# A change to a kernel

A Trainium2 kernel in Tile. Each change is traced through the code before it is run; then its result is given, and at the end why.

## The inputs

From the reference program:

~~~python
D_MODEL = 1024
BATCH = 1
SEQ = 1024
DEPTH = 1
DEC_BATCH = 8
DEC_SEQ = 1
PAST_LEN = 8192
PAGE_SIZE = 128
D_LRU = D_MODEL // 2
D_S5 = D_MODEL - D_LRU
D_MIX = D_LRU + D_S5
LRU_HEADS = 8
LRU_HEAD_DIM = D_LRU // LRU_HEADS
CONV_W = 4
LRU_C = 8.0
S5_GROUP = 16
S5_GROUPS = D_S5 // S5_GROUP
S5_STATE = 64
D_FF = int(math.ceil(8 * D_MODEL / 3 / 256)) * 256
EPS = 1e-6
DT_MIN = 1e-3
DT_MAX = 1e-1
kernel_name = 'hymba_rglru_s5_adaln_decode_step'
F32 = jnp.float32
_first_inputs = setup_inputs
_narrow_inputs = setup_inputs
~~~

The reference program's inputs, by name, type and shape:

~~~text
x_prompt: float32 [1, 1024, 1024]
x_sample: float32 [8, 1, 1024]
state_conv: float32 [1, 8, 3, 512]
state_lru: float32 [1, 8, 512]
state_s5_re: float32 [1, 8, 32, 64]
state_s5_im: float32 [1, 8, 32, 64]
c_prompt: float32 [1, 1024]
c_sample: float32 [8, 1024]
ada_w: float32 [1, 1024, 6144]
ada_b: float32 [1, 6144]
norm1_g: float32 [1, 1024]
w_in: float32 [1, 1024, 1536]
conv_w: float32 [1, 4, 512]
conv_b: float32 [1, 512]
lru_wa: float32 [1, 8, 64, 64]
lru_ba: float32 [1, 512]
lru_wx: float32 [1, 8, 64, 64]
lru_bx: float32 [1, 512]
lru_lambda: float32 [1, 512]
s5_lambda_re: float32 [1, 32, 64]
s5_lambda_im: float32 [1, 32, 64]
s5_log_dt: float32 [1, 32]
s5_b_re: float32 [1, 32, 64, 16]
s5_b_im: float32 [1, 32, 64, 16]
s5_c_re: float32 [1, 32, 16, 64]
s5_c_im: float32 [1, 32, 16, 64]
s5_d: float32 [1, 512]
s5_w_glu: float32 [1, 512, 1024]
g_lru_out: float32 [1, 512]
g_s5_out: float32 [1, 512]
w_out: float32 [1, 1024, 1024]
norm2_g: float32 [1, 1024]
ffn_w_gate: float32 [1, 1024, 2816]
ffn_w_up: float32 [1, 1024, 2816]
ffn_w_down: float32 [1, 2816, 1024]
final_norm_g: float32 [1024]
~~~

## The kernel

This version passes the check below. Parts that the changes do not touch are left out, as marked.

~~~python
import math
from contextlib import ExitStack
import concourse.bass as bass
import concourse.tile as tile
from concourse import mybir
from concourse.masks import make_identity
from concourse._compat import with_exitstack
F32 = mybir.dt.float32
F32R = mybir.dt.float32r
I32 = mybir.dt.int32
AF = mybir.ActivationFunctionType
ALU = mybir.AluOpType
ENG = mybir.EngineType
PSUM = bass.MemoryType.PSUM
DRAM = bass.MemoryType.DRAM
P = 128
T = 1024
NS = 8
TT = T + NS
TX = TT + 10
NC = 3
CW = TT // NC
D = 1024
DK = D // P
FF = 2816
NFF = FF // P
GROUPS = (6, 6, 6, 4)
LAST = ((0, 388), (388, 388), (776, 256))
EPS = 1e-6
MAGIC = 1.5 * 2.0 ** 23
# ... lines 31 to 36 left out
PI_SAFE = 3.1415925
PACK = [
# ... lines 39 to 46 left out
PACK_W = _o
@with_exitstack
def body(ctx, tc, a, o):
    nc = tc.nc
    V, S, G, PE = nc.vector, nc.scalar, nc.gpsimd, nc.tensor
    ctx.enter_context(tc.manual_schedule(engines={ENG.PE}))
    cp = ctx.enter_context(tc.tile_pool(name="cp", bufs=1))
    wp = ctx.enter_context(tc.tile_pool(name="wp", bufs=2))
    fp = ctx.enter_context(tc.tile_pool(name="fp", bufs=24))
    pm = ctx.enter_context(tc.tile_pool(name="pm", bufs=5, space=PSUM))
    psm = ctx.enter_context(tc.tile_pool(name="psm", bufs=2, space=PSUM))
    pad = ctx.enter_context(tc.tile_pool(name="pad", bufs=1, space=PSUM))
    dr = ctx.enter_context(tc.tile_pool(name="dr", bufs=1, space=DRAM))
    def tt(out, x, y, op, e=None):
        (e or V).tensor_tensor(out=out, in0=x, in1=y, op=op)
    def mul(out, x, y, e=None):
        tt(out, x, y, ALU.mult, e)
    def add(out, x, y, e=None):
        tt(out, x, y, ALU.add, e)
    def sub(out, x, y, e=None):
        tt(out, x, y, ALU.subtract, e)
    def ts(out, x, s1, op0, s2=None, op1=None):
        if op1 is None:
            V.tensor_scalar(out=out, in0=x, scalar1=s1, scalar2=None, op0=op0)
        else:
            V.tensor_scalar(out=out, in0=x, scalar1=s1, scalar2=s2, op0=op0, op1=op1)
    def stt(out, x, s, op0, y, op1):
        V.scalar_tensor_tensor(out=out, in0=x, scalar=s, in1=y, op0=op0, op1=op1)
    def f(name, w=TX, dt=F32):
        return fp.tile([P, w], dt, tag="F", name=name, padded_shape=[P, TX])
    def small(name):
        return psm.tile([P, 512], F32, tag="sm", name=name)
    def split(hi, lo, src, e=None):
        S.activation(hi, src, AF.Copy)
        tt(lo, src, hi.bitcast(F32), ALU.subtract, e)
    ident = cp.tile([P, P], F32, name="ident")
    make_identity(nc, ident)
    ones = cp.tile([P, P], F32, name="ones")
    G.memset(ones, 1.0)
    epst = cp.tile([P, 1], F32, name="epst")
    G.memset(epst, EPS)
    hpit = cp.tile([P, 1], F32, name="hpit")
    G.memset(hpit, math.pi / 2)
    sct = cp.tile([P, DK, 32], F32, name="sct")
    G.memset(sct, 0.0)
    pk = cp.tile([P, PACK_W], F32, name="pk")
    ct = cp.tile([P, DK, 9], F32, name="ct")
    def par(name):
        s, w = PACK_AT[name]
        return pk[:, s:s + w]
    s5ctx = ExitStack()
    ad = s5ctx.enter_context(tc.tile_pool(name="ad", bufs=2))
    def load_raw(src, name, n=1024):
        wf = wp.tile([P, n], F32, tag="wf", bufs=2, name=f"wf_{name}")
        nc.sync.dma_start(out=wf, in_=src)
        return wf
    def split_w(wf, name, n=1024, pool=None, tags=("wh", "wl"), e=None):
        q = pool or wp
        wh = q.tile([P, n], F32R, tag=tags[0], name=f"wh_{name}")
        wl = q.tile([P, n], F32R, tag=tags[1], name=f"wl_{name}")
        split(wh, wl, wf, e)
        return wh, wl
    def load_w(src, name, n=1024, pool=None, tags=("wh", "wl"), e=None):
        return split_w(load_raw(src, name, n), name, n, pool, tags, e)
    def mm3(ps, w, x, first, last):
        (wh, wl), (xh, xl) = w, x
        PE.matmul(ps, lhsT=wh, rhs=xh, start=first, stop=False)
        PE.matmul(ps, lhsT=wh, rhs=xl, start=False, stop=False)
        PE.matmul(ps, lhsT=wl, rhs=xh, start=False, stop=last)
    def cols(pair, c):
        return tuple(t[:, c * CW:(c + 1) * CW] for t in pair)
    def wcols(pair, k):
        return tuple(t[:, k * P:(k + 1) * P] for t in pair)
    def acc_bank(name, w=CW):
        return pm.tile([P, 512], F32, tag="mm", name=name)[:, 0:w]
    def project(w, xin, nk, c, name, cut=True):
        b = acc_bank(f"{name}_{c}")
        for k in range(nk):
            mm3(b, wcols(w, k), cols(xin[k], c) if cut else xin[k], k == 0, k == nk - 1)
        return b
    hpool = []
    def h_(name, w=TT, dt=F32):
        return hpool[0].tile([P, w], dt, tag="H", name=name)
    def chunk(name, w=CW):
        return hpool[0].tile([P, w], F32, tag="C", bufs=8, name=name)
    def rstd_sums(ss, n, name, w=CW, alloc=None):
        k = -(-w // P)
        pc = small(f"pc_{name}")
        for i in range(k):
            s = min(i * P, w - P)
            for t in ss:
                PE.matmul(pc[:, i:i + 1], lhsT=t[:, s:s + P], rhs=ones[:, 0:1], start=t is ss[0], stop=t is ss[-1])
        r = cp.tile([P, 9], F32, tag="rstd", bufs=2, name=f"rs_{name}")
        S.activation(r[:, 0:k], pc[:, 0:k], AF.Sqrt, bias=epst, scale=1.0 / n)
        V.reciprocal(r[:, 0:k], r[:, 0:k])
        dgs = []
        for c in range(0, k, 3):
            m = min(3, k - c)
            dg = (alloc or chunk)(f"dg_{name}{c}", 3 * P).rearrange("p (a b) -> p a b", a=3)[:, 0:m]
            tt(dg, ident.unsqueeze(1).to_broadcast([P, m, P]), r[:, c:c + m].unsqueeze(2).to_broadcast([P, m, P]),
               ALU.mult)
            dgs.append(dg)
        return dgs
    def rstd_spread(dgs, name, dst, w=CW):
        k = -(-w // P)
        for c in range(0, k, 3):
            m = min(3, k - c)
            e = min(w, (c + m) * P) - c * P
            pb = small(f"pb_{name}{c}")
            for i in range(m):
                l = min(P, e - i * P)
                PE.matmul(pb[:, i * P:i * P + l], lhsT=ones, rhs=dgs[c // 3][:, i, P - l:], start=True, stop=True)
            S.activation(dst[:, c * P:c * P + e], pb[:, 0:e], AF.Copy)
    mod = cp.tile([P, 6, DK, 9], F32, name="mod")
    shf = cp.tile([P, DK, 10], F32, name="shf")
    G.memset(shf, 0.0)
    adab = par("ada_b").rearrange("p (a d) -> p a d", a=6)
    def ada_load(part, i, alloc):
        w = []
        for pc in range(2):
            wf = alloc(f"ad{part}_{i}_{pc}").rearrange("p (a b) -> p a b", a=4)
            nc.sync.dma_start(out=wf, in_=a["ada"][4 * part + i, :, 4 * pc:4 * pc + 4])
            w.append(wf)
        return w
    def ada_dot(w, name):
        pa = pad.tile([P, 512], F32, tag="pa", name=f"pa_{name}")
        for pc in range(2):
            for st in range(4):
                PE.matmul(pa[32 * st:32 * st + 32, 0:256], lhsT=sct[:, 4 * pc + st], rhs=w[pc][:, st],
                          start=pc == 0, stop=pc == 1, tile_position=(0, 32 * st))
        sb = ad.tile([P, 256], F32, tag="adas", bufs=1, name=f"adas_{name}")
        S.activation(sb, pa[:, 0:256], AF.Copy)
        return sb, pa[:, 256:288]
    def ada_sum(sb, pt):
        for i in range(2):
            PE.matmul(pt[:, i * 16:i * 16 + 9], lhsT=sb[:, i * P:(i + 1) * P], rhs=sel[:, 0:9], start=True, stop=True)
    def ada_out(sb, pt, part, i):
        ada_sum(sb, pt)
        d = slice(2 * i, 2 * i + 2)
        dst = mod[:, part, d] if part else shf[:, d, 0:9]
        tt(dst, pt[:, 0:32].rearrange("p (a b) -> p a b", a=2)[:, :, 0:9],
           adab[:, part, d].unsqueeze(2).to_broadcast([P, 2, 9]), ALU.add)
    opening = ExitStack()
    opening.enter_context(tc.manual_schedule(engines={ENG.SP, ENG.Activation, ENG.DVE, ENG.Pool}))
    sp = s5ctx.enter_context(tc.tile_pool(name="sp", bufs=1))
    ebctx = ExitStack()
    eb = ebctx.enter_context(tc.tile_pool(name="eb", bufs=1))
    xs, s_raw, w_raw, sh_raw = [], [], [], []
    def load_x(d):
        xs.append(f(f"x{d}"))
        nc.sync.dma_start(out=xs[d][:, 0:TT], in_=a["xt"][d])
    def load_scale(i):
        s_raw.append(ada_load(1, i, lambda n: f(n, 1024)))
    def load_shift(i):
        pool, tag, n = (ad, "ad", 2) if i in (0, 3) else (eb, "es", 3)
        sh_raw.append(ada_load(0, i, lambda name: pool.tile([P, 1024], F32, tag=tag, bufs=n, name=name)))
    def load_w01(m):
        w_raw.append(eb.tile([P, 1024], F32, tag="w01", bufs=2, name=f"w01_{m}"))
        nc.sync.dma_start(out=w_raw[m], in_=a["w_in"][m])
# ... lines 206 to 226 left out
    sel = cp.tile([P, 16], F32, name="sel")
    add(sel, ident[:, 0:16], ident[:, 32:48])
    add(sel, sel, ident[:, 64:80])
    add(sel, sel, ident[:, 96:112])
    A0, B0, B1, B2 = 24, 12, 20, 12
    tctx = ExitStack()
    tp = tctx.enter_context(tc.tile_pool(name="tp", bufs=10))
    tmpc = [0]
    def tmp(w, dt=F32):
        tmpc[0] += 1
        return (cp if w == 4 else tp).tile([P, w], dt, tag=f"tmp{w}", bufs=10 if w <= 16 else 4, name=f"tmp{w}_{tmpc[0]}")
# ... lines 238 to 260 left out
        t1, t2, t3, t4 = tmp(w), tmp(w), tmp(w), tmp(w)
# ... lines 262 to 275 left out
    dt_ = cp.tile([P, 16], F32, name="dt_")
    mag = cp.tile([P, 16], F32, name="mag")
    rot = cp.tile([P, 2, 8, 16], F32, name="rot")
    apw = cp.tile([P, 2, 16, 9], F32, name="apw")
    apr = cp.tile([P, 2, 16, 8], F32, name="apr")
    fr, fi = cp.tile([P, 16], F32, name="fr"), cp.tile([P, 16], F32, name="fi")
    mag8 = cp.tile([P, 16], F32, name="mag8")
    cl = cp.tile([P, 4], F32, name="cl")
    ncl = cp.tile([P, 4], F32, name="ncl")
    lr, li = par("lr"), par("li")
    rc, rs = rot[:, 0].rearrange("p k q -> p (k q)"), rot[:, 1].rearrange("p k q -> p (k q)")
    x1 = cp.tile([P, 16], F32, name="x1_")
# ... lines 288 to 318 left out
        S.activation(rc, ra, AF.Sin, bias=hpit, scale=-1.0)
# ... lines 320 to 324 left out
        n1, n2 = tmp(128), tmp(128)
# ... lines 326 to 386 left out
    def lru_decay_scale():
        lam = par("lam")
        l1, l2, z, s2, q = tmp(4), tmp(4), tmp(4), tmp(4), tmp(4)
        stt(l1, lam, -1.0, ALU.mult, lam, ALU.min)
        yield
        yield from acc_exp(z, l1, 4)
        ts(l2, z, 2.0, ALU.add)
        yield
        V.reciprocal(l2, l2)
        yield
        mul(z, z, l2)
        yield
        mul(s2, z, z)
        yield
        ts(q, s2, 1.0 / 19, ALU.mult)
        yield
        for k in (17, 15, 13, 11, 9, 7, 5, 3):
            stt(q, q, 1.0 / k, ALU.add, s2, ALU.mult)
            yield
        stt(q, q, 1.0, ALU.add, z, ALU.mult)
        yield
        ts(l1, lam, 0.0, ALU.min, 8.0, ALU.mult)
        yield
        stt(cl, q, -16.0, ALU.mult, l1, ALU.add)
        yield
        ts(ncl, cl, -1.0, ALU.mult)
        yield
    g1 = cp.tile([P, DK, 9], F32, name="g1")
    n1b = cp.tile([P, DK], F32, name="n1b")
    stt(n1b, adab[:, 1], 1.0, ALU.add, par("n1"), ALU.mult)
    bias = cp.tile([P, 12, 9], F32, name="bias")
    hn, sqs = [], []
    ORDER = (2, 0, 1)
    kk = CW // 8
    def in_cols(pair, c):
        return tuple(t[:, 2 * CW:TX] for t in pair) if c == 2 else cols(pair, c)
    def in_bank(name, c):
        return acc_bank(name, CW + 10 if c == 2 else CW)
    early = [(m, c) for m in range(2) for c in range(NC)]
    banks = {mc: (acc_bank if mc[0] == 0 or mc[1] < 2 else lambda n: small(n)[:, 0:CW])(f"u{mc[0]}_{mc[1]}")
             for mc in early}
    def pump(gens, n):
        for _ in range(n):
            for g in list(gens):
                if next(g, gens) is gens:
                    gens.remove(g)
            if not gens:
                break
    def scale_out(i, sb, pt):
        ada_sum(sb, pt)
        for j in range(2):
            d = 2 * i + j
            ts(g1[:, d], pt[:, 16 * j:16 * j + 9], par("n1")[:, d:d + 1], ALU.mult, n1b[:, d:d + 1], ALU.add)
    def stage(d):
        x = xs[d]
        hh, hl = f(f"hnh{d}", dt=F32R), f(f"hnl{d}", dt=F32R)
        hn.append((hh, hl))
        S.activation(hh[:, 0:T], x[:, 0:T], AF.Copy, scale=g1[:, d, 0:1])
        mul(x[:, TT:TT + 8], x[:, T:TT], g1[:, d, 1:9], G)
        mul(hh[:, T:TT], x[:, T:TT], g1[:, d, 1:9], G)
        sub(hl[:, T:TT], x[:, TT:TT + 8], hh[:, T:TT].bitcast(F32), G)
        stt(hl[:, 0:T], x[:, 0:T], g1[:, d, 0:1], ALU.mult, hh[:, 0:T].bitcast(F32), ALU.subtract)
    def t4(name):
        return sp.tile([P, 4, 144], F32, tag="t4", bufs=4, name=name)
    def square(d):
        sqs.append(f(f"sq1_{d}", TT))
        S.activation(sqs[d], xs[d][:, 0:TT], AF.Square)
    def add_square(d, e=None):
        add(sqs[0], sqs[0], sqs[d], e)
    def first(d, m, cs=range(NC)):
        for c in cs:
            mm3(banks[m, c], wcols(w01[m], d), cols(hn[d], c), d == 0, d == DK - 1)
    def in_proj(m, c, w):
        b = in_bank(f"in{m}_{c}", c)
        for k in range(DK):
            mm3(b, wcols(w, k), in_cols(hn[k], c), k == 0, k == DK - 1)
        return b
    ups = {}
    def up_view(m, c):
        n = min((c + 1) * kk, P) - c * kk
        return ups[m][:, 0:T].rearrange("p (j k) -> p k j", j=8)[:, c * kk:c * kk + n], 8 * n
    def kj(t):
        return t.rearrange("p (k j) -> p k j", j=8)
    def evac(m, c, b, plain=False):
        if m not in ups:
            ups[m] = f(f"up{m}", TT)
        v, n = up_view(m, c)
        if plain:
            S.activation(v, kj(b[:, 0:n]), AF.Copy)
            if n < CW:
                S.activation(ups[m][:, T:TT], b[:, n:CW], AF.Copy)
        else:
            rb = rb1[:, c * CW:(c + 1) * CW]
            mul(v, kj(b[:, 0:n]), kj(rb[:, 0:n]))
            if n < CW:
                mul(ups[m][:, T:TT], b[:, n:CW], rb[:, n:CW])
# ... lines 483 to 486 left out
    sb = ada_dot(s_raw[0], "s0")
# ... lines 488 to 495 left out
    sb = ada_dot(s_raw[1], "s1")
# ... lines 497 to 501 left out
    scr, scr2, scr3 = (cp.tile([P, 1], F32, name=f"scr{i}") for i in range(3))
    for i in range(1, 4):
# ... lines 504 to 513 left out
        if i < 3:
            sb = ada_dot(s_raw[i + 1], f"s{i + 1}")
        first(d, 0)
        square(d)
        if i < 3:
            scale_out(i + 1, *sb)
        square(d + 1)
        first(d, 1)
        first(d + 1, 0)
        first(d + 1, 1)
        if i < 3:
            pump(small_b, B0)
    add(sqs[6], sqs[6], sqs[5])
    add(sqs[6], sqs[6], sqs[7])
    add_square(6)
    split_in2 = split_w(w_in[2], "in2", pool=fp, tags=("F", "F"))
    load_shift(2)
    load_shift(3)
    rsb = dict(enumerate(sh_raw))
    rsb[0] = ada_dot(rsb[0], "h0")
    pc1 = small("pc1")
    for i in range(9):
        s = min(i * P, TT - P)
        PE.matmul(pc1[:, i:i + 1], lhsT=sqs[0][:, s:s + P], rhs=ones[:, 0:1], start=True, stop=True)
    pump(small_b, B2)
    bank20 = in_proj(2, 0, split_in2)
    rb1 = f("rb1", TT)
    r1 = cp.tile([P, 9], F32, tag="rstd", bufs=2, name="r1")
    for c in range(NC):
        evac(0, c, banks[0, c], True)
    S.activation(r1, pc1[:, 0:9], AF.Sqrt, bias=epst, scale=1.0 / D)
    V.reciprocal(r1, r1)
    dgs = []
    for c in range(NC):
        dg = t4(f"dg1_{c}").rearrange("p a b -> p (a b)")[:, 0:3 * P].rearrange("p (a b) -> p a b", a=3)
        tt(dg, ident.unsqueeze(1).to_broadcast([P, 3, P]), r1[:, 3 * c:3 * c + 3].unsqueeze(2).to_broadcast([P, 3, P]),
           ALU.mult)
        dgs.append(dg)
    for c in range(NC):
        pb = (small if c == 2 else lambda n: acc_bank(n, 512))(f"pb1_{c}")
        e = min(TT, 3 * (c + 1) * P) - 3 * c * P
        for i in range(3):
            l = min(P, e - i * P)
            PE.matmul(pb[:, i * P:i * P + l], lhsT=ones, rhs=dgs[c][:, i, P - l:], start=True, stop=True)
        S.activation(rb1[:, 3 * c * P:3 * c * P + e], pb[:, 0:e], AF.Copy)
    for c in range(NC):
        evac(1, c, banks[1, c])
    v, _ = ups[0][:, 0:T].rearrange("p (j k) -> p k j", j=8), 0
    mul(v, v, kj(rb1[:, 0:T]))
    mul(ups[0][:, T:TT], ups[0][:, T:TT], rb1[:, T:TT])
    pump(small_b, 999)
    tctx.close()
    nop = [S.activation(scr, epst, AF.Copy), V.tensor_copy(scr2, epst), G.memset(scr3, 0.0)]
    opening.close()
    after = ExitStack()
    for ins in nop:
        after.enter_context(tc.issue_after(ins.ins))
    def take_bias(m, b):
        ts(bias[:, m], b[:, 0:9], 0.0, ALU.add)
    def first_bias():
        pb = small("pbias")
        for m in range(2):
            for k in range(DK):
                PE.matmul(pb[:, 16 * m:16 * m + 9], lhsT=w_raw[m][:, k * P:(k + 1) * P], rhs=shf[:, k, 0:9],
                          start=k == 0, stop=k == DK - 1)
        for m in range(2):
            take_bias(m, pb[:, 16 * m:16 * m + 9])
    def shift_cols(i):
        for d in (2 * i, 2 * i + 1):
            hh, hl = hn[d]
            S.activation(hh[:, TT:TX], shf[:, d], AF.Copy)
            sub(hl[:, TT:TX], shf[:, d], hh[:, TT:TX].bitcast(F32), G)
    def up_done(m):
        up = ups[m]
        S.activation(up[:, 0:T], up[:, 0:T], AF.Identity, bias=bias[:, m, 0:1])
        add(up[:, T:TT], up[:, T:TT], bias[:, m, 1:9], G)
        s5_in(m, up)
    def in_out(m, c, b, dst):
        cc = slice(c * CW, (c + 1) * CW)
        mul(dst[:, cc], b[:, 0:CW], rb1[:, cc])
        if c == 2:
            take_bias(m, b[:, CW:CW + 9])
            add(dst[:, T:TT], dst[:, T:TT], bias[:, m, 1:9], G)
    sp2 = []
    sq = [{} for _ in range(4)]
    etb = sp.tile([P, 2, 16, 16], F32, name="etb")
    eta = sp.tile([P, 2, 16, 8], F32, name="eta")
    def tpl(name):
        return sp.tile([P, 4, P], F32, tag="tpl", bufs=2, name=name)
# ... lines 603 to 619 left out
    fin = sp.tile([P, 2, 16, 9], F32, name="fin")
# ... lines 621 to 631 left out
    yd = [dr.tile([8, P, P], F32, name=f"yd{i}") for i in range(4)]
    ysd = [dr.tile([P, 8], F32, name=f"ysd{i}") for i in range(4)]
    def s5_in_tables(f_):
        q0 = 4 * f_
        bc_ = sp.tile([P, 2, 2, 4, 16], F32, tag="bc", bufs=1, name=f"bc{f_}")
        nc.sync.dma_start(out=bc_, in_=a["s5bc"][f_])
        br, bi = bc_[:, 0, 0], bc_[:, 0, 1]
        bb = sp.tile([P, 2, 4, 16], F32, tag="bb", bufs=1, name=f"bb{f_}")
        bst = sp.tile([P, 8, 32], F32, tag="bst", bufs=1, name=f"bst{f_}")
# ... lines 641 to 643 left out
        w = [sp.tile([P, 4, 16], F32, tag="bw", bufs=2, name=f"bw{i}_{f_}") for i in range(2)]
# ... lines 645 to 654 left out
        pb = sp.tile([P, 4, 2, 8, 16], F32, tag="pbr", bufs=1, name=f"pb{f_}")
# ... lines 656 to 666 left out
        sq[f_].update(bc=bc_, pb=pb, bst=bst)
    def s5_out_tables(f_):
# ... lines 669 to 680 left out
        ost = sp.tile([P, 8, 144], F32, tag="ost", bufs=1, name=f"ost{f_}")
# ... lines 682 to 686 left out
        sq[f_].update(ost=ost)
    def s5_rot(f_):
        q0 = 4 * f_
        et = sp.tile([P, 2, 4, P], F32, tag="et", bufs=1, name=f"et{f_}")
        ev = et.rearrange("p r q (a b) -> p r q a b", b=16)
        A = [eta[:, i, q0:q0 + 4].unsqueeze(3).to_broadcast([P, 4, 8, 16]) for i in range(2)]
        B = [etb[:, i, q0:q0 + 4].unsqueeze(2).to_broadcast([P, 4, 8, 16]) for i in range(2)]
# ... lines 694 to 701 left out
    def s5_turn(f_):
        pb = sq[f_]["pb"]
        pt_ = sp.tile([P, 4, 2, 2, 64], F32, tag="pst", bufs=1, name=f"pst{f_}")
# ... lines 705 to 714 left out
    def s5_toeplitz(f_):
        bst, ost = sq[f_]["bst"], sq[f_]["ost"]
# ... lines 717 to 721 left out
        kt = sp2[0].tile([P, 2, P], F32, tag="kt", bufs=1, name=f"kt{f_}")
# ... lines 723 to 725 left out
        kd = dr.tile([2, 4, 16, P], F32, name=f"kd{f_}")
        for st in range(4):
            nc.sync.dma_start(out=kd[:, st].rearrange("a c k -> c a k"), in_=kt[32 * st:32 * st + 16])
        tm = sp2[0].tile([P, 8, P], F32, tag="tm", bufs=1, name=f"tm{f_}")
# ... lines 730 to 734 left out
    def s5_in(f_, up):
        ud = dr.tile([8, P, P], F32, name=f"ud{f_}")
        usd = dr.tile([P, 8], F32, name=f"usd{f_}")
        nc.sync.dma_start(out=ud.rearrange("j p k -> p j k"), in_=up[:, 0:T].rearrange("p (j k) -> p j k", j=8))
        nc.sync.dma_start(out=usd, in_=up[:, T:TT])
        u = sp2[0].tile([P, 8, 144], F32, tag="u", bufs=2, name=f"u{f_}")
        G.memset(u[:, :, 0:8], 0.0)
        G.memset(u[:, :, 136:144], 0.0)
        nc.sync.dma_start(out=u[:, :, 8:136], in_=ud.rearrange("j (c g) k -> (j c) g k", g=8))
        nc.sync.dma_start(out=u[112:128, :, 0:8], in_=usd.rearrange("(c g) b -> c g b", g=8))
        nc.sync.dma_start(out=u[0:16, :, 136:144], in_=usd.rearrange("(c g) b -> c g b", g=8))
        sq[f_]["u"] = u
    def s5_drive(f_, half):
        pr = sq[f_]
        if half == 0:
            pr["vt"] = sp2[0].tile([P, 2, 4, 136], F32, tag="vt", bufs=1, name=f"vt{f_}")
# ... lines 751 to 762 left out
    def s5_state(f_):
        q0, pr = 4 * f_, sq[f_]
        vt, et = pr["vt"], pr["et"]
# ... lines 766 to 784 left out
        xt_ = sp2[0].tile([P, 8, 136], F32, tag="xt", bufs=1, name=f"xt{f_}")
# ... lines 786 to 795 left out
    def s5_out(f_, half):
        pr = sq[f_]
        if half == 0:
            pr["yg"] = sp2[0].tile([P, 8, 136], F32, tag="yg", bufs=1, name=f"yg{f_}")
# ... lines 800 to 813 left out
    def s5_end():
        nc.sync.dma_start(out=o["o_s5"], in_=fin)
    def gy_load(f_):
        gy = h_(f"gy{f_}")
        nc.sync.dma_start(out=gy[:, 0:T].rearrange("p (j k) -> p j k", j=8), in_=yd[f_].rearrange("j p k -> p j k"))
        nc.sync.dma_start(out=gy[:, T:TT], in_=ysd[f_])
        gh, gl_ = h_(f"gyh{f_}", dt=F32R), h_(f"gyl{f_}", dt=F32R)
        gv = gy[:, 0:T].rearrange("p (j k) -> p k j", j=8)
        hv = gh[:, 0:T].rearrange("p (k j) -> p k j", j=8)
        lv = gl_[:, 0:T].rearrange("p (k j) -> p k j", j=8)
        S.activation(hv, gv, AF.Copy)
        tt(lv, gv, hv.bitcast(F32), ALU.subtract)
        split(gh[:, T:TT], gl_[:, T:TT], gy[:, T:TT])
        return gh, gl_
    def u_out(m, c, b):
        evac(m, c, b)
        if c == 2:
            take_bias(m, b[:, CW:CW + 9])
        if (m, c) in ((3, 1), (3, 2)):
            up_done(m - (c == 1))
    lxs, xc, gt = {}, {}, {}
    ol = cp.tile([P, 4, 36], F32, name="ol")
# ... lines 836 to 854 left out
    def gt_out(m, c, b):
        if c == 2:
            gt[m] = f(f"gt{m}", TT) if m < 3 else h_(f"gt{m}")
        t = gt[m]
        in_out(8 + m, c, b, t)
        if c == 2:
            S.activation(t[:, T:TT], t[:, T:TT], AF.Gelu_apprx_tanh)
        if c == 1:
            S.activation(t[:, 0:T], t[:, 0:T], AF.Gelu_apprx_tanh, bias=bias[:, 8 + m, 0:1])
    rest = [(p, i) for p in (0, 2, 4, 3, 5) for i in range(4)]
    def rest_load(j):
        rsb[j] = ada_load(*rest[j], lambda n: ad.tile([P, 1024], F32, tag="ad", bufs=2, name=n))
    def rest_dot(j):
        rsb[j] = ada_dot(rsb[j], "r%d_%d" % rest[j])
    def rest_out(j):
        p, i = rest[j]
        ada_out(*rsb[j], p, i)
        if p == 0:
            shift_cols(i)
    R0, R1, I0, I1 = 3, 1.25, 4, 5
    CLOSE = 27
    before = {}
    def at(i, fn, *args):
        before.setdefault(i, []).append((fn, args))
    SEQ = [(2, 0), (2, 1), (3, 0), (2, 2), (3, 1), (3, 2)] + [(m, c) for m in range(4, 12) for c in ORDER]
    def first_done():
        first_bias()
        ebctx.close()
        sp2.append(s5ctx.enter_context(tc.tile_pool(name="sp2", bufs=1)))
        up_done(0)
        up_done(1)
    for j in range(4):
        at((0, 2, 3, 3)[j], rest_out, j)
        if j < 3:
            at((1, 2, 3)[j], rest_dot, j + 1)
    at(3, first_done)
    at(4, pump, [lru_decay_scale()], 99)
    for j in range(4, 20):
        i = int(R0 + R1 * (j - 4))
        at(i, rest_load, j)
        at(i + 2, rest_dot, j)
        at(i + 3, rest_out, j)
    for f_ in range(4):
        i0 = int(I0 + I1 * f_)
        at(max(0, i0 - 4), s5_in_tables, f_)
        at(max(0, i0 - 1), s5_out_tables, f_)
        at(max(0, i0 - 1), s5_rot, f_)
# ... lines 902 to 908 left out
    for i, (m, c) in enumerate(SEQ):
        for fn, args in before.get(i, []):
            fn(*args)
        if i == CLOSE:
            s5_end()
            s5ctx.close()
            hp = ctx.enter_context(tc.tile_pool(name="hp", bufs=15))
            hpool.append(hp)
            gy = [gy_load(f_) for f_ in range(4)]
        if (m, c) == (11, 2):
            wabf = wp.tile([P, 2, 4, P], F32, tag="wf", bufs=2, name="wabf")
# ... lines 920 to 943 left out
    wabh = wp.tile([P, 2, 4, P], F32R, tag="wh", name="wabh")
    wabl = wp.tile([P, 2, 4, P], F32R, tag="wl", name="wabl")
# ... lines 946 to 948 left out
    def lru_gates(m):
        xh, xl = xcs[m]
        pair = []
        for nm, wi_, bias_ in (("r", 0, par("ba")), ("i", 1, par("bx"))):
            t = f(f"{nm}{m}", TT)
            for c in range(NC):
                b = acc_bank(f"{nm}{m}_{c}")
                mm3(b, (wabh[:, wi_, m], wabl[:, wi_, m]), cols((xh, xl), c), True, True)
                S.activation(t[:, c * CW:(c + 1) * CW], b, AF.Sigmoid, bias=bias_[:, m:m + 1])
            pair.append(t)
        gates.append(pair)
    def lru_exp(m):
        r, i = gates[m]
        mul(i, i, xc[m], G)
        als.append(f(f"al{m}", TT))
        S.activation(als[m], r, AF.Exp, scale=cl[:, m:m + 1])
    def lru_tanh(m):
        r, i = gates[m]
        S.activation(r, r, AF.Tanh, scale=ncl[:, m:m + 1])
        asq = f(f"asq{m}", TT)
        mul(asq, als[m], als[m])
        stt(r, asq, 1.0, ALU.add, r, ALU.mult)
    def lru_scan(m):
        r, i = gates[m]
        S.activation(r, r, AF.Sqrt)
        mul(i, i, r)
        mul(r[:, T:TT], als[m][:, T:TT], l0[:, m])
        add(r[:, T:TT], r[:, T:TT], i[:, T:TT])
        V.tensor_tensor_scan(out=r[:, 0:T], data0=als[m][:, 0:T], data1=i[:, 0:T], initial=0.0,
                             op0=ALU.mult, op1=ALU.add)
        G.tensor_copy(ol[:, m, 3:12], r[:, T - 1:TT])
        mul(gt[m], r, gt[m])
    def glu(m, w, c):
        if c == 0:
            s5o.append(h_(f"s5o{m}"))
        t = s5o[m]
        bb = project(tuple(x[:, 0:512] for x in w), gy, 4, c, f"zb{m}")
        ba = project(tuple(x[:, 512:1024] for x in w), gy, 4, c, f"za{m}")
        cc = slice(c * CW, (c + 1) * CW)
        S.activation(t[:, cc], bb, AF.Sigmoid)
        mul(t[:, cc], ba, t[:, cc])
# ... lines 990 to 998 left out
    def half_part(h, tiles, m, lo=0, hi=TT):
        nm, cc, x = h["name"], slice(lo, hi), tiles[m]
        if m == len(h["hh"]):
            h["hh"].append(f(f"h{nm}{m}", TT, F32R))
            h["hl"].append(h["low"](f"hl{nm}{m}", TT, F32R))
            h["sq"].append(f(f"sq{nm}{m}", TT))
        hh, sq, g = h["hh"][m], h["sq"][m], h["gain"][:, m:m + 1]
        S.activation(sq[:, cc], x[:, cc], AF.Square)
        S.activation(hh[:, cc], x[:, cc], AF.Copy, scale=g)
        stt(h["hl"][m][:, cc], x[:, cc], g, ALU.mult, hh[:, cc].bitcast(F32), ALU.subtract)
        if m:
            add(h["sq"][0][:, cc], h["sq"][0][:, cc], sq[:, cc])
    def half_rb(r, name, al):
        rb = al(f"rb_{name}", TT)
        rstd_spread(r, name, rb, TT)
        grb = cp.tile([P, DK, 8], F32, tag="grb", bufs=2, name=f"grb_{name}")
        mul(grb, mod[:, 2, :, 1:9], rb[:, T:TT].unsqueeze(1).to_broadcast([P, DK, 8]), G)
        return rb, grb
    def out_add(x, b, rbs, m, c):
        rb, grb = rbs
        s = c * CW
        n = min(CW, T - s)
        t = chunk(f"oa{m}_{c}_{dst_id[0]}")
        dst_id[0] += 1
        stt(t[:, 0:n], b[:, 0:n], mod[:, 2, m, 0:1], ALU.mult, rb[:, s:s + n], ALU.mult)
        if n < CW:
            mul(t[:, n:CW], b[:, n:CW], grb[:, m])
        add(x[:, s:s + CW], x[:, s:s + CW], t, G)
    def gated_add(dst, b, part, m, s, w=CW):
        n = min(w, T - s)
        stt(dst[:, s:s + n], b[:, 0:n], mod[:, part, m, 0:1], ALU.mult, dst[:, s:s + n], ALU.add)
        if n < w:
            t = cp.tile([P, 8], F32, tag="gs", bufs=4, name=f"gs{part}_{m}_{dst_id[0]}")
            dst_id[0] += 1
            mul(t, b[:, n:w], mod[:, part, m, 1:9])
            add(dst[:, T:TT], t, dst[:, T:TT])
    dst_id = [0]
    hs5 = dict(name="s", gain=par("gs"), low=h_, hh=[], hl=[], sq=[])
    hlr = dict(name="l", gain=par("gl"), low=f, hh=[], hl=[], sq=[])
# ... lines 1038 to 1057 left out
    for mp in range(4):
# ... lines 1059 to 1061 left out
        for i in range(2):
# ... lines 1063 to 1068 left out
            for c in range(NC):
                bs.append(project(wm, mg, 4, c, f"os{m}"))
                if m == 1 and c == 1:
                    rbs = half_rb(r, "s", f)
                    for c_ in range(NC):
                        out_add(x32[0], held[c_], rbs, 0, c_)
            if m == 0:
                held = bs
                r = rstd_sums((hs5["sq"][0],), 512, "s", TT)
            else:
                for c in range(NC):
                    out_add(x, bs[c], rbs, m, c)
        if mp == 0:
            for m in range(4):
                lru_scan(m)
            nc.sync.dma_start(out=o["o_lru"], in_=ol)
            ordered.close()
        half_part(hlr, lru, mp)
        wos.append(load_w(a["w_out"][0, mp], f"ol{mp}", pool=hp, tags=("H", "H"), e=G))
        if mp == 3:
            r = rstd_sums((hlr["sq"][0],), 512, "l", TT)
    mg = list(zip(hlr["hh"], hlr["hl"]))
    g2n = cp.tile([P, DK, 9], F32, name="g2n")
    for d in range(DK):
# ... lines 1093 to 1095 left out
    def piece(c, i):
        k = 16 * c + i
        if k % 3 == 0:
            hold.append((h_ if k // 3 in (9, 10) else f)(f"h2_{k // 3}", TT, F32R))
        return hold[k // 3][:, (k % 3) * CW:(k % 3 + 1) * CW]
    def norm2(c, d, rb):
        cc = slice(c * CW, (c + 1) * CW)
        n = min(CW, T - c * CW)
        t = chunk(f"hnt{c}_{d}")
        mul(t, x32[d][:, cc], rb, G if d % 2 else V)
        if n < CW:
            mul(t[:, n:CW], t[:, n:CW], g2n[:, d, 1:9])
            add(t[:, n:CW], t[:, n:CW], mod[:, 3, d, 1:9])
        S.activation(t[:, 0:n], t[:, 0:n], AF.Identity, scale=g2n[:, d, 0:1], bias=mod[:, 3, d, 0:1])
        hi, lo = piece(c, 2 * d), piece(c, 2 * d + 1)
        hn2.setdefault(c, []).append((hi, lo))
        S.activation(hi, t, AF.Copy)
        return lambda: sub(lo, t, hi.bitcast(F32))
    def norm2_rb(c):
        rb = chunk(f"rbc{c}")
        rstd_spread(sums[c], f"n2_{c}", rb, CW)
        return rb
    def gather(ssc, c, m):
        cc = slice(c * CW, (c + 1) * CW)
        if m == 0:
            S.activation(ssc, x32[m][:, cc], AF.Square)
            return lambda: None
        q = chunk(f"sqc{c}_{m}")
        S.activation(q, x32[m][:, cc], AF.Square)
        return lambda: add(ssc, ssc, q)
    sums, todo, later = {}, [], []
    for c in range(NC):
        ssc = chunk(f"ssc{c}")
        bs = []
        for m in range(DK):
            w = tuple(t[:, 512 * (m % 2):512 * (m % 2 + 1)] for t in wos[m // 2])
            bs.append(project(w, mg, 4, c, f"ol{m}"))
            if c == 0 and m == 0:
                continue
            if c == 0 and m == 1:
                rbs = half_rb(r, "l", h_)
            now = []
            for i in ((0, 1) if c == 0 and m == 1 else (m,)):
                out_add(x32[i], bs[i], rbs, i, c)
                now.append(gather(ssc, c, i))
            if todo:
                now.append(norm2(*todo.pop(0)))
            for fn in later:
                fn()
            later = now
            if c > 0 and m == 2:
                sums[c - 1] = rstd_sums((sums[c - 1],), D, f"n2_{c - 1}")
            if c > 0 and m == 4:
                rb = norm2_rb(c - 1)
                todo = [(c - 1, d, rb) for d in range(DK)]
        sums[c] = ssc
    for args in todo:
        later.append(norm2(*args))
    for fn in later:
        fn()
    def ff_w(ff, **at_):
        return load_w(a["w_gu"][ff, 0], f"g{ff}", **at_), load_w(a["w_gu"][ff, 1], f"u{ff}", **at_)
    def ff_in(ff, w, c, pair):
        bg = project(w[0], hn2[c], DK, c, f"fg{ff}", cut=False)
        bu = project(w[1], hn2[c], DK, c, f"fu{ff}", cut=False)
        cc = slice(c * CW, (c + 1) * CW)
        h = chunk(f"h{ff}_{c}")
        S.activation(h, bg, AF.Silu)
        mul(h, bu, h)
        split(pair[0][:, cc], pair[1][:, cc], h)
    def ff_pair(ff):
        return h_(f"hh{ff}", dt=F32R), h_(f"hl{ff}", dt=F32R)
    ff = 0
    for gi, ng in enumerate(GROUPS[:-1]):
        hs_ = []
        if gi == 0:
            ws = [ff_w(0), ff_w(1, pool=hp, tags=("H", "H"))]
            hs_ = [ff_pair(0), ff_pair(1)]
            ff_in(0, ws[0], 0, hs_[0])
            sums[2] = rstd_sums((sums[2],), D, "n2_2")
            ff_in(0, ws[0], 1, hs_[0])
            rb = norm2_rb(2)
            for fn in [norm2(2, d, rb) for d in range(DK)]:
                fn()
            for f_, c in ((1, 0), (1, 1), (0, 2), (1, 2)):
                ff_in(f_, ws[f_], c, hs_[f_])
            ff = 2
        while len(hs_) < ng:
            w = ff_w(ff)
            hs_.append(ff_pair(ff))
            for c in range(NC):
                ff_in(ff, w, c, hs_[-1])
            ff += 1
# ... lines 1189 to 1194 left out
    for i in range(ng):
        w = ff_w(ff)
        hs_.append(ff_pair(ff))
        for c in range(NC):
            ff_in(ff, w, c, hs_[-1])
        ff += 1
    ws = []
    for mp in range(4):
        pool, tag = (hp, "H") if mp < 2 else (fp, "F")
        w = load_w(a[f"w_dn{gi}"][mp], f"dn{gi}_{mp}", pool=pool, tags=(tag, tag))
        ws += [tuple(t[:, 0:512] for t in w), tuple(t[:, 512:1024] for t in w)]
    def final(c, r):
        s, n = LAST[c]
        cc = slice(s, s + n)
        rb = f(f"rbf{c}", n)
        rstd_spread(r, f"nf_{c}", rb, n)
        for m in range(DK):
            mul(x32[m][:, cc], x32[m][:, cc], rb[:, 0:n], G if m % 3 == 2 or c < 2 and m % 3 == 0 else V)
            nc.sync.dma_start(out=o["y"][m, :, cc], in_=x32[m][:, cc])
    for c, (s, n) in enumerate(LAST):
        cc = slice(s, s + n)
        ssc = f(f"ssf{c}", n)
        for m in range(DK):
            b = acc_bank(f"dn{gi}_{m}_{c}", n)
            for k in range(ng):
                mm3(b, wcols(ws[m], k), tuple(t[:, cc] for t in hs_[k]), k == 0, k == ng - 1)
            gated_add(x32[m], b, 5, m, s, n)
            if m == 0:
                S.activation(ssc, x32[m][:, cc], AF.Square)
            else:
                q = f(f"sqf{c}_{m}", n)
                S.activation(q, x32[m][:, cc], AF.Square)
                if m < DK - 1:
                    add(ssc, ssc, q)
            S.activation(x32[m][:, cc], x32[m][:, cc], AF.Copy, scale=par("nf")[:, m:m + 1])
            if c > 0 and m == 1:
                r = rstd_sums(sums, D, f"nf_{c - 1}", LAST[c - 1][1])
            if c > 0 and m == 3:
                final(c - 1, r)
        sums = (ssc, q)
    final(2, rstd_sums(sums, D, "nf_2", n))
_OUT = {"y": (DK, P, TT), "o_lru": (P, 4, 36), "o_s5": (P, 2, 16, 9)}
def layout(inputs):
    import numpy as np
    g = {k: np.asarray(v) for k, v in inputs.items()}
    c_ = np.ascontiguousarray
    r = {}
    x = np.concatenate([g["x_prompt"][0], g["x_sample"][:, 0]], 0)
    r["xt"] = c_(x.T).reshape(DK, P, TT)
    cc = np.concatenate([g["c_prompt"], g["c_sample"]], 0)
    r["ct"] = c_(cc.T.reshape(DK, P, 9).transpose(1, 0, 2))
    aw = g["ada_w"][0].reshape(DK, P, 6, D)
    r["ada"] = c_(aw.reshape(DK, P, 24, 256).transpose(2, 1, 0, 3))
    def feat(v, lead=()):
        n = v.shape[-1] // P
        v = v.reshape(v.shape[:-1] + (n, P))
        return np.moveaxis(v, -1, 0).reshape(P, -1)
    def pairs(v):
        v = v.reshape((16, 2, 64) + v.shape[2:])
        return np.moveaxis(v, 0, 2).reshape((P, 16) + v.shape[3:])
    dk = np.zeros((4, 32, 8), np.float32)
    dk[:, :16] = g["s5_d"][0].reshape(8, 4, 16).transpose(1, 2, 0)
    hr, hi = (g[k][0].transpose(1, 2, 0) for k in ("state_s5_re", "state_s5_im"))
    parts = {
        "ada_b": feat(g["ada_b"][0]), "n1": feat(g["norm1_g"][0]), "n2": feat(g["norm2_g"][0]),
        "nf": feat(g["final_norm_g"]), "cw": feat(g["conv_w"][0]), "cb": feat(g["conv_b"][0]),
        "ba": feat(g["lru_ba"][0]), "bx": feat(g["lru_bx"][0]), "lam": feat(g["lru_lambda"][0]),
        "gl": feat(g["g_lru_out"][0]), "gs": feat(g["g_s5_out"][0]),
        "lr": pairs(g["s5_lambda_re"][0]), "li": pairs(g["s5_lambda_im"][0]),
        "ldt": pairs(np.repeat(g["s5_log_dt"][0][:, None], 64, 1)), "dk": dk.reshape(P, 8),
        "cst": g["state_conv"][0].reshape(NS, 3, 4, P).transpose(3, 2, 1, 0).reshape(P, 96),
        "l0": g["state_lru"][0].reshape(NS, 4, P).transpose(2, 1, 0).reshape(P, 32),
        "h0r": pairs(hr).reshape(P, 128), "h0i": pairs(hi).reshape(P, 128),
    }
    r["pack"] = c_(np.concatenate([parts[n] for n, _ in PACK], 1))
    b = np.stack([pairs(g["s5_b_re"][0]), pairs(g["s5_b_im"][0])], 1)
    c = np.stack([pairs(g[k][0].transpose(0, 2, 1)) for k in ("s5_c_re", "s5_c_im")], 1)
    bc = np.stack([b, c], 1).reshape(P, 2, 2, 4, 4, 16)
    r["s5bc"] = c_(bc.transpose(3, 0, 1, 2, 4, 5))
    r["h0s"] = c_(np.concatenate([hr.transpose(1, 0, 2), hi.transpose(1, 0, 2)], 0))
    wi = g["w_in"][0]
    u = wi[:, 1024:].reshape(D, 4, 8, 16).transpose(0, 1, 3, 2).reshape(D, 512)
    wi = np.concatenate([u, wi[:, :1024]], 1)
    r["w_in"] = c_(wi.reshape(DK, P, 12, P).transpose(2, 1, 0, 3)).reshape(12, P, 1024)
    for n, k in (("wa", "lru_wa"), ("wx", "lru_wx")):
        r[n] = c_(g[k][0].reshape(4, 2, 64, 64).transpose(1, 2, 0, 3))
    wg = g["s5_w_glu"][0].reshape(4, 8, 16, 2, 4, P).transpose(4, 2, 1, 3, 0, 5)
    r["w_glu"] = c_(wg[:, :, :, ::-1]).reshape(4, P, 1024)
    wo = g["w_out"][0].reshape(2, 4, P, 4, 2, P).transpose(0, 3, 2, 4, 1, 5)
    r["w_out"] = c_(wo).reshape(2, 4, P, 1024)
    gu = np.stack([g["ffn_w_gate"][0], g["ffn_w_up"][0]], 0).reshape(2, DK, P, NFF, P)
    r["w_gu"] = c_(gu.transpose(3, 0, 2, 1, 4)).reshape(NFF, 2, P, 1024)
    dn = g["ffn_w_down"][0].reshape(NFF, P, DK, P)
    k0 = 0
    for i, n in enumerate(GROUPS):
        w = dn[k0:k0 + n]
        if i < len(GROUPS) - 1:
            r[f"w_dn{i}"] = c_(w.transpose(2, 1, 0, 3)).reshape(DK, P, n * P)
        else:
            r[f"w_dn{i}"] = c_(w.reshape(n, P, 4, 2, P).transpose(2, 1, 3, 0, 4)).reshape(4, P, 2 * n * P)
        k0 += n
    return r
# ... lines 1297 to 1302 left out
    def chan(v):
        return v.transpose(2, 1, 0).reshape(v.shape[2], 512)
# ... lines 1305 to 1312 left out
def kernel(**inputs):
    import concourse.bacc as _bacc
    from concourse.bass_utils import run_bass_kernel_spmd as _run
    arrays = layout(inputs)
    nc = _bacc.Bacc("TRN2", target_bir_lowering=False, num_devices=1)
    a = {k: nc.dram_tensor(k, v.shape, mybir.dt.from_np(v.dtype), kind="ExternalInput").ap() for k, v in arrays.items()}
    o = {k: nc.dram_tensor(k, s, F32, kind="ExternalOutput").ap() for k, s in _OUT.items()}
    with tile.TileContext(nc, schedule_with_timeline_sim=True) as tc:
        body(tc, a, o)
    r = _run(nc, [arrays], core_ids=[0])
    return unlayout(r.results[0])
~~~

## The check

Each version is built for the chip and then run in the instruction-level simulator with its race detector on. The run must end, and the outputs must be finite and agree with the reference within bounds. A version can fail by a data race, a semaphore race, a deadlock, NaN or inf, wrong values, a read of memory that it has not written, or a refusal by the build. The simulator fills memory that was never written with NaN and refuses most reads of bytes that still belong to an earlier tile. Tile gives a tile its slot at its first write; tiles of one tag take their slots in the order in which the code first writes them, while other ready work may be reordered; a deadlock over slots is found when the kernel is built.

## Change 1, to the kernel above

~~~diff
--- before.py
+++ after.py
@@ -129,34 +129,16 @@
         return hpool[0].tile([P, w], dt, tag="H", name=name)
     def chunk(name, w=CW):
         return hpool[0].tile([P, w], F32, tag="C", bufs=8, name=name)
-    def rstd_sums(ss, n, name, w=CW, alloc=None):
-        k = -(-w // P)
-        pc = small(f"pc_{name}")
-        for i in range(k):
-            s = min(i * P, w - P)
+    def rstd(ss, n, name, dst, w=CW, banks=None):
+        k = -(-w // 512)
+        w = w // k
+        for c in range(k):
+            cc = slice(c * w, (c + 1) * w)
+            b = (banks or (small, small, lambda n: pad.tile([P, 512], F32, tag="pa", name=n)))[c](f"pr_{name}_{c}")
             for t in ss:
-                PE.matmul(pc[:, i:i + 1], lhsT=t[:, s:s + P], rhs=ones[:, 0:1], start=t is ss[0], stop=t is ss[-1])
-        r = cp.tile([P, 9], F32, tag="rstd", bufs=2, name=f"rs_{name}")
-        S.activation(r[:, 0:k], pc[:, 0:k], AF.Sqrt, bias=epst, scale=1.0 / n)
-        V.reciprocal(r[:, 0:k], r[:, 0:k])
-        dgs = []
-        for c in range(0, k, 3):
-            m = min(3, k - c)
-            dg = (alloc or chunk)(f"dg_{name}{c}", 3 * P).rearrange("p (a b) -> p a b", a=3)[:, 0:m]
-            tt(dg, ident.unsqueeze(1).to_broadcast([P, m, P]), r[:, c:c + m].unsqueeze(2).to_broadcast([P, m, P]),
-               ALU.mult)
-            dgs.append(dg)
-        return dgs
-    def rstd_spread(dgs, name, dst, w=CW):
-        k = -(-w // P)
-        for c in range(0, k, 3):
-            m = min(3, k - c)
-            e = min(w, (c + m) * P) - c * P
-            pb = small(f"pb_{name}{c}")
-            for i in range(m):
-                l = min(P, e - i * P)
-                PE.matmul(pb[:, i * P:i * P + l], lhsT=ones, rhs=dgs[c // 3][:, i, P - l:], start=True, stop=True)
-            S.activation(dst[:, c * P:c * P + e], pb[:, 0:e], AF.Copy)
+                PE.matmul(b[:, 0:w], lhsT=ones, rhs=t[:, cc], start=t is ss[0], stop=t is ss[-1])
+            S.activation(dst[:, cc], b[:, 0:w], AF.Sqrt, bias=epst, scale=1.0 / n)
+            V.reciprocal(dst[:, cc], dst[:, cc])
     mod = cp.tile([P, 6, DK, 9], F32, name="mod")
     shf = cp.tile([P, DK, 10], F32, name="shf")
     G.memset(shf, 0.0)
@@ -198,8 +180,10 @@
     def load_scale(i):
         s_raw.append(ada_load(1, i, lambda n: f(n, 1024)))
     def load_shift(i):
-        pool, tag, n = (ad, "ad", 2) if i in (0, 3) else (eb, "es", 3)
-        sh_raw.append(ada_load(0, i, lambda name: pool.tile([P, 1024], F32, tag=tag, bufs=n, name=name)))
+        at_ = {0: (ad, [P, 1024], "ad", 2), 1: (eb, [P, 1024], "es", 2), 2: (fp, [P, 1024], "F", 24), 3: (ad, [P, 1024], "ad", 2)}
+        pool, shape, tag, n = at_[i]
+        kw = dict(padded_shape=[P, TX]) if pool is fp else {}
+        sh_raw.append(ada_load(0, i, lambda name: pool.tile(shape, F32, tag=tag, bufs=n, name=name, **kw)))
     def load_w01(m):
         w_raw.append(eb.tile([P, 1024], F32, tag="w01", bufs=2, name=f"w01_{m}"))
         nc.sync.dma_start(out=w_raw[m], in_=a["w_in"][m])
@@ -228,7 +212,7 @@
     add(sel, ident[:, 0:16], ident[:, 32:48])
     add(sel, sel, ident[:, 64:80])
     add(sel, sel, ident[:, 96:112])
-    A0, B0, B1, B2 = 24, 12, 20, 12
+    A0, B0, B1, B2, M2 = 24, 12, 20, 12, 3
     tctx = ExitStack()
     tp = tctx.enter_context(tc.tile_pool(name="tp", bufs=10))
     tmpc = [0]
@@ -520,42 +504,27 @@
         square(d + 1)
         first(d, 1)
         first(d + 1, 0)
-        first(d + 1, 1)
+        if i < 3:
+            first(d + 1, 1)
         if i < 3:
             pump(small_b, B0)
     add(sqs[6], sqs[6], sqs[5])
     add(sqs[6], sqs[6], sqs[7])
     add_square(6)
     split_in2 = split_w(w_in[2], "in2", pool=fp, tags=("F", "F"))
+    for c in range(NC):
+        evac(0, c, banks[0, c], True)
     load_shift(2)
+    sb = ada_dot(sh_raw[0], "h0")
+    first(7, 1)
+    ada_out(*sb, 0, 0)
     load_shift(3)
     rsb = dict(enumerate(sh_raw))
-    rsb[0] = ada_dot(rsb[0], "h0")
-    pc1 = small("pc1")
-    for i in range(9):
-        s = min(i * P, TT - P)
-        PE.matmul(pc1[:, i:i + 1], lhsT=sqs[0][:, s:s + P], rhs=ones[:, 0:1], start=True, stop=True)
+    rb1 = f("rb1", TT)
     pump(small_b, B2)
+    rstd((sqs[0],), D, "n1", rb1, TT, [lambda n: acc_bank(n, 512)] * NC)
     bank20 = in_proj(2, 0, split_in2)
-    rb1 = f("rb1", TT)
-    r1 = cp.tile([P, 9], F32, tag="rstd", bufs=2, name="r1")
-    for c in range(NC):
-        evac(0, c, banks[0, c], True)
-    S.activation(r1, pc1[:, 0:9], AF.Sqrt, bias=epst, scale=1.0 / D)
-    V.reciprocal(r1, r1)
-    dgs = []
-    for c in range(NC):
-        dg = t4(f"dg1_{c}").rearrange("p a b -> p (a b)")[:, 0:3 * P].rearrange("p (a b) -> p a b", a=3)
-        tt(dg, ident.unsqueeze(1).to_broadcast([P, 3, P]), r1[:, 3 * c:3 * c + 3].unsqueeze(2).to_broadcast([P, 3, P]),
-           ALU.mult)
-        dgs.append(dg)
-    for c in range(NC):
-        pb = (small if c == 2 else lambda n: acc_bank(n, 512))(f"pb1_{c}")
-        e = min(TT, 3 * (c + 1) * P) - 3 * c * P
-        for i in range(3):
-            l = min(P, e - i * P)
-            PE.matmul(pb[:, i * P:i * P + l], lhsT=ones, rhs=dgs[c][:, i, P - l:], start=True, stop=True)
-        S.activation(rb1[:, 3 * c * P:3 * c * P + e], pb[:, 0:e], AF.Copy)
+    rsb[1] = ada_dot(sh_raw[1], "h1")
     for c in range(NC):
         evac(1, c, banks[1, c])
     v, _ = ups[0][:, 0:T].rearrange("p (j k) -> p k j", j=8), 0
@@ -869,7 +838,7 @@
     def rest_out(j):
         p, i = rest[j]
         ada_out(*rsb[j], p, i)
-        if p == 0:
+        if p == 0 and j > 0:
             shift_cols(i)
     R0, R1, I0, I1 = 3, 1.25, 4, 5
     CLOSE = 27
@@ -884,9 +853,12 @@
         up_done(0)
         up_done(1)
     for j in range(4):
-        at((0, 2, 3, 3)[j], rest_out, j)
-        if j < 3:
-            at((1, 2, 3)[j], rest_dot, j + 1)
+        if j:
+            at(j, rest_out, j)
+        else:
+            at(0, shift_cols, 0)
+        if 0 < j < 3:
+            at(j, rest_dot, j + 1)
     at(3, first_done)
     at(4, pump, [lru_decay_scale()], 99)
     for j in range(4, 20):
@@ -1008,9 +980,7 @@
         stt(h["hl"][m][:, cc], x[:, cc], g, ALU.mult, hh[:, cc].bitcast(F32), ALU.subtract)
         if m:
             add(h["sq"][0][:, cc], h["sq"][0][:, cc], sq[:, cc])
-    def half_rb(r, name, al):
-        rb = al(f"rb_{name}", TT)
-        rstd_spread(r, name, rb, TT)
+    def half_rb(rb, name):
         grb = cp.tile([P, DK, 8], F32, tag="grb", bufs=2, name=f"grb_{name}")
         mul(grb, mod[:, 2, :, 1:9], rb[:, T:TT].unsqueeze(1).to_broadcast([P, DK, 8]), G)
         return rb, grb
@@ -1069,12 +1039,13 @@
             for c in range(NC):
                 bs.append(project(wm, mg, 4, c, f"os{m}"))
                 if m == 1 and c == 1:
-                    rbs = half_rb(r, "s", f)
+                    rbs = half_rb(r, "s")
                     for c_ in range(NC):
                         out_add(x32[0], held[c_], rbs, 0, c_)
             if m == 0:
                 held = bs
-                r = rstd_sums((hs5["sq"][0],), 512, "s", TT)
+                r = f("rb_s", TT)
+                rstd((hs5["sq"][0],), 512, "s", r, TT)
             else:
                 for c in range(NC):
                     out_add(x, bs[c], rbs, m, c)
@@ -1086,7 +1057,8 @@
         half_part(hlr, lru, mp)
         wos.append(load_w(a["w_out"][0, mp], f"ol{mp}", pool=hp, tags=("H", "H"), e=G))
         if mp == 3:
-            r = rstd_sums((hlr["sq"][0],), 512, "l", TT)
+            r = h_("rb_l")
+            rstd((hlr["sq"][0],), 512, "l", r, TT)
     mg = list(zip(hlr["hh"], hlr["hl"]))
     g2n = cp.tile([P, DK, 9], F32, name="g2n")
     for d in range(DK):
@@ -1113,7 +1085,7 @@
         return lambda: sub(lo, t, hi.bitcast(F32))
     def norm2_rb(c):
         rb = chunk(f"rbc{c}")
-        rstd_spread(sums[c], f"n2_{c}", rb, CW)
+        rstd((sums[c],), D, f"n2_{c}", rb)
         return rb
     def gather(ssc, c, m):
         cc = slice(c * CW, (c + 1) * CW)
@@ -1133,7 +1105,7 @@
             if c == 0 and m == 0:
                 continue
             if c == 0 and m == 1:
-                rbs = half_rb(r, "l", h_)
+                rbs = half_rb(r, "l")
             now = []
             for i in ((0, 1) if c == 0 and m == 1 else (m,)):
                 out_add(x32[i], bs[i], rbs, i, c)
@@ -1144,9 +1116,8 @@
                 fn()
             later = now
             if c > 0 and m == 2:
-                sums[c - 1] = rstd_sums((sums[c - 1],), D, f"n2_{c - 1}")
-            if c > 0 and m == 4:
                 rb = norm2_rb(c - 1)
+            if c > 0 and m == M2:
                 todo = [(c - 1, d, rb) for d in range(DK)]
         sums[c] = ssc
     for args in todo:
@@ -1172,9 +1143,8 @@
             ws = [ff_w(0), ff_w(1, pool=hp, tags=("H", "H"))]
             hs_ = [ff_pair(0), ff_pair(1)]
             ff_in(0, ws[0], 0, hs_[0])
-            sums[2] = rstd_sums((sums[2],), D, "n2_2")
+            rb = norm2_rb(2)
             ff_in(0, ws[0], 1, hs_[0])
-            rb = norm2_rb(2)
             for fn in [norm2(2, d, rb) for d in range(DK)]:
                 fn()
             for f_, c in ((1, 0), (1, 1), (0, 2), (1, 2)):
@@ -1203,11 +1173,9 @@
         pool, tag = (hp, "H") if mp < 2 else (fp, "F")
         w = load_w(a[f"w_dn{gi}"][mp], f"dn{gi}_{mp}", pool=pool, tags=(tag, tag))
         ws += [tuple(t[:, 0:512] for t in w), tuple(t[:, 512:1024] for t in w)]
-    def final(c, r):
+    def final(c, rb):
         s, n = LAST[c]
         cc = slice(s, s + n)
-        rb = f(f"rbf{c}", n)
-        rstd_spread(r, f"nf_{c}", rb, n)
         for m in range(DK):
             mul(x32[m][:, cc], x32[m][:, cc], rb[:, 0:n], G if m % 3 == 2 or c < 2 and m % 3 == 0 else V)
             nc.sync.dma_start(out=o["y"][m, :, cc], in_=x32[m][:, cc])
@@ -1228,11 +1196,14 @@
                     add(ssc, ssc, q)
             S.activation(x32[m][:, cc], x32[m][:, cc], AF.Copy, scale=par("nf")[:, m:m + 1])
             if c > 0 and m == 1:
-                r = rstd_sums(sums, D, f"nf_{c - 1}", LAST[c - 1][1])
+                r = f(f"rbf{c - 1}", LAST[c - 1][1])
+                rstd(sums, D, f"nf_{c - 1}", r, LAST[c - 1][1])
             if c > 0 and m == 3:
                 final(c - 1, r)
         sums = (ssc, q)
-    final(2, rstd_sums(sums, D, "nf_2", n))
+    r = f("rbf2", n)
+    rstd(sums, D, "nf_2", r, n)
+    final(2, r)
 _OUT = {"y": (DK, P, TT), "o_lru": (P, 4, 36), "o_s5": (P, 2, 16, 9)}
 def layout(inputs):
     import numpy as np
~~~

### Trace

1. Hunks in order.
- `rstd_sums` and `rstd_spread` become `rstd`: an all-ones matmul into a `sm`, `pa` or `mm` bank, Sqrt into `dst`, reciprocal in place.
- `load_shift`: i=1 goes to `es` with bufs 2, i=2 to `F`; 0 and 3 stay on `ad`.
- New constant `M2` = 3.
- Opening: `first(7, 1)` moves later, the m=0 evacuation earlier; `ada_dot` and `ada_out` for shift 0 run here; `rstd` "n1" uses three `mm` banks; `ada_dot` "h1" (`pa`, `adas`) is added.
- `rest_out` skips `shift_cols` at j=0; the `at` table is reordered.
- `half_rb` takes a ready `rb`; `rb_s` (`F`) and `rb_l` (`H`) are written earlier.
- `norm2_rb` calls `rstd` at m=2; `todo` is set at m=3.
- The FFN start (through `norm2_rb`) and the callers of `final` use `rstd`.

2. `rstd` arithmetic. `out = lhsT.T @ rhs` with `lhsT=ones` [128,128] gives every output partition the column sum over the 128 partitions of `t`. For w=1032: k=3, w=344, columns 0:344, 344:688, 688:1032, all of `dst`. For 344, 388 and 256: k=1. Each output is at most 388 fp32, inside one 512-column bank. With two tiles in `sums`, `start` is set on `ssc` only and `q` adds onto the same columns. Sqrt reads PSUM on ScalarE with the pointer bias `epst`; the reciprocal is SBUF to SBUF on VectorE. All operands are fp32, as `ones` and `dgs` were. The inner `lambda n` shadows `n` only in its own body, so `scale=1.0 / n` keeps D or 512.

3. `mm` slots in the opening (bufs 5). `banks` holds (0,0), (0,1), (0,2), (1,0), (1,1) in `mm` and (1,2) in `sm`. Does n1 wait on something queued behind it? PE order: `first(7,0)`, dot h0, `first(7,1)`, `ada_sum`, three n1 matmuls, `in_proj(2,0)`, dot h1. The n1 banks take the three slots freed by the plain `evac(0, c)`, which depends on `first(7,0)` and stands earlier on ScalarE. `bank20` needs a fourth slot: n1_0 is released by its Sqrt, which needs the n1 matmul before it and, as the first write of `rb1`, an `F` slot. `evac(1, c)` reads `rb1` after the reciprocals on VectorE, and `first(7,1)` has closed those groups. The chain runs forward throughout.

4. `pa` (bufs 1) and `adas` (bufs 1). Sequence: pa_s3, read by `scale_out(3)` in trip i=2; pa_h0, released by `ada_out(*sb, 0, 0)`; pa_h1, whose `pt` stays until `rest_out(1)` at index 1. The next `ada_dot` is `rest_dot(2)`, listed after `rest_out(1)` at the same index. Index 2: out 2, dot 3. Index 3: out 3, `first_done`, then `rest_load(4)`; `rest_dot(4)` is at 5. The old table gave the same alternation of dot and out. `ada_sum` with `start=True` clears written-bits of the `pa` bank after `sb` was copied out, so no open group loses its sum. The adas_h1 copy on ScalarE waits only for `ada_sum` of h0, earlier on PE.

5. Shift weights. `load_shift(0)` and `(1)` are called in lines left out; `sh_raw[0]` is indexed after `load_shift(2)` appended, as the old `enumerate` assumed. `es` now holds the two tiles of shift 1 in two slots, freed by dot h1 before `ebctx.close()`. `ad` holds shift 0; the `load_shift(3)` DMAs wait for dot h0, which precedes them in the code. `rest_load(4)` waits for `rest_dot(3)` at index 2.

6. `F` slots in the opening (24). After stage 7: 16 `hn` tiles, plus `sqs[0]`, plus the other squares until the three adds retire them. `split_in2` adds 2 (19), `ups[0]` 1 (20), shift 2 adds 2 (22), `rb1` 1 (23). The n1 matmuls then free `sqs[0]` (22), `ups[1]` makes 23, `ups[2]` at the evacuation of (2,0) makes 24. `rest_dot(2)` at index 1 frees two slots before (3,0) wants `ups[3]`. Are `xs` still live? `x32[0]` and its loads lie in lines left out; the old peak here (16 + `sqs[0]` + 2 + `ups[0]`, `rb1`, `ups[1]`) allows at most three further tiles in the passing code, and the new peak of 24 tolerates none. `xs[d]` is last read by `stage` and `square` in printed lines. The writes keep code order: the shift-2 DMA waits behind `ups[0]`, whose producers do not need the SP queue. The count fits with no margin.

7. Shift columns. `shf[:, 0:2, 0:9]` is written by the new `ada_out(..., 0, 0)`, column 9 by the memset; `shift_cols(0)` at index 0 reads it afterwards. `shift_cols` 1, 2, 3 come at indices 1, 2, 3. The first reader of `hn[:, TT:TX]` is (2,2), index 3, after its `before` list; `first_bias` follows `rest_out(3)`. The condition `p == 0 and j > 0` holds for j=1..3, and j≥4 has p≠0. Every `hn` tile has its tail written before the read.

8. "s" and "l" norms. Default banks: `small`, `small`, `pa`. The last `rest_out(19)` is at int(3+18.75)+3 = 24, so `pa` is free, and `pad` lives in `ctx`. Each bank is released by its Sqrt. During "s" `held` keeps three `mm` banks and m=1 takes two more before `half_rb`; `rstd` needs no `mm` slot. `rb_s` is written about two projections earlier, at m=0 of mp=0, while the old `rb_s` was live through the same later code; whether an `F` slot is free at that point depends on lines left out, but between old and new positions only `project` calls are printed, which free no `F` tile. `rb_l` (`H`, 15 slots) comes after the last `load_w`; between there and its old place stand two projections and no `H` release. The peak is unchanged.

9. `norm2`. `sums[c-1]` is complete? At c-1, m=7 the last `add(ssc, ssc, q)` sits in `later` and runs at c, m=0, before m=2. `todo` set at m=3 pops d=0..3 at m=4..7 and d=4..7 at m=0..3 of the next chunk; at m=3 the pop precedes the reassignment, so d=7 is not lost. For c=2 the tail loop takes d=4..7. `piece` order stays rising in k. Tag `C` (8): at c=2, m=2 live are ssc1, ssc2, rbc0, rbc1, two `q`, two `hnt`, and `oa` briefly; the earlier `later` and the `out_add` add retire before `rstd` writes rbc1. At m=3: ssc2, rbc0, rbc1, oa, q2, q3, hnt, hnt = 8, and `oa` frees without a later tile. It fits.

10. FFN start and `final`. ssc2's last add ran in the tail loop. `sums` at m=1 is the previous chunk's pair; `r` is written at m=1, read at m=3. `hpool` `chunk` use drops.

11. Weighing. No certain fault was found. The riskiest new access is the shift-2 load into `F`, closed by `rest_dot(2)` at index 1; hidden live `F` tiles could give a slot deadlock at build. The forecast is a pass.

Verdict before the run: it passes the check (chance of passing: 70 in 100).

### Result

The version passed the check.

## Why change 1 passed

A near version deadlocked:

~~~text
DeadlockException: Deadlock detected!
Tile ad2_0_0_958 (needed by I-959, InstDMACopy from kernel.py::150) is waiting for a slot of tag 'ad' of pool 'ad' (bufs=2); all of that tag's slots are held by ad0_3_0_606, ad0_3_1_608.
Tile pa_r0_2_815 (needed by I-816, InstMatmult from kernel.py::157) is waiting for a slot of tag 'pa' of pool 'pad' (bufs=1); all of that tag's slots are held by pa_h1_664.
Tile wf_in7_1788 (needed by I-1789, InstDMACopy from kernel.py::101) is waiting for a slot of tag 'wf' of pool 'wp' (bufs=2); all of that tag's slots are held by wf_in5_1308, wf_in6_1498.
[cut]
~~~

From that version to this one:

~~~diff
--- before.py
+++ after.py
@@ -855,9 +855,9 @@
     for j in range(4):
         if j:
-            at((0, 1, 2, 3)[j], rest_out, j)
+            at(j, rest_out, j)
         else:
             at(0, shift_cols, 0)
-        if j < 2:
-            at(1 + j, rest_dot, j + 2)
+        if 0 < j < 3:
+            at(j, rest_dot, j + 1)
     at(3, first_done)
     at(4, pump, [lru_decay_scale()], 99)
~~~

The tightest place is tag `pa` of pool `pad`, `bufs=1`. `ada_dot` returns `pa[:, 256:288]` as `pt`, so the tile stays live until `ada_out` has run `ada_sum(sb, pt)` on TensorE and the `tt` has read it. The change leaves `pa_h1` open at the end of the opening, and `tc.manual_schedule(engines={ENG.PE})` likely holds TensorE to code order. The rule comes from the code and the message: each dot's out must be written before the next dot.

`at` appends, so order within an index is call order. Here `at(j, rest_out, j)` precedes `at(j, rest_dot, j + 1)`: index 1 runs out 1, dot 2; index 2 runs out 2, dot 3; index 3 runs out 3. The original table alternated the same way.

In the near version trip j=0 calls `at(1 + j, rest_dot, j + 2)`, so index 1 runs dot 2 before out 1. The message shows it: `pa_r0_2_815` (I-816) waits for the slot held by `pa_h1_664`, whose release needs the `ada_sum` written after I-816. `ad2_0_0_958` follows from it: `ad0_3_0_606` and `ad0_3_1_608` are freed by `rest_dot(3)`, which comes later. The `wf_in7_1788` wait is likely downstream too. Tile found the cycle while building, so no program resulted. A chip run of the passing version: not run.

The trace in hindsight. Step 4 decided it: `rest_dot(2)` is listed after `rest_out(1)` at index 1.

Step 6 overcounts the old peak in its bracket, 16+1+2+3 = 22: `sqs[0]` is last read by the `pc1` matmuls, before `rb1` can be written, so at most 21 of those tiles are live together, and "at most three further tiles" holds as an upper bound. Step 4 is false in "waits only for `ada_sum` of h0": the copy also reads `pa[:, 0:256]`, so it needs the h1 matmuls. Step 11 ranked the `F` load riskiest; the near version broke on `pa`.

Steps 5, 6 and 8 rested on left-out lines: the first two `load_shift` calls, the `x32` loads, and `F` use around `rb_s`. The build found no slot deadlock and the outputs agreed with the reference, which settles those doubts.

To carry over. When a change reorders a table of deferred calls that share a one-slot PSUM tag, write out the call list at each index in append order. Check that the last TensorE use of the held tile comes before the first write of the next tile of that tag.
